# A change to a kernel

A Trainium2 kernel in raw Bass. Each change is traced through the code before it is run; then its result is given, and at the end why.

## The inputs

From the reference program:

~~~python
D_MODEL = 1024
BATCH = 1
SEQ = 512
DEPTH = 2
N_EVEN = (DEPTH + 1) // 2
N_ODD = DEPTH // 2
ALPHA = (2 * DEPTH) ** 0.25
BETA = (8 * DEPTH) ** -0.25
LN_EPS = 1e-5
SC_WIDTH = D_MODEL
SC_KERNEL = 3
SSM_INNER = D_MODEL
SSM_HEADDIM = 64
SSM_HEADS = SSM_INNER // SSM_HEADDIM
SSM_GROUPS = 2
SSM_STATE = 128
SSM_CONV = 4
SSM_CHUNK = 128
SSM_XBC = SSM_INNER + 2 * SSM_GROUPS * SSM_STATE
MIX0_IN = 3 * SC_WIDTH + SSM_INNER + SSM_XBC + SSM_HEADS
MIX0_OUT = SC_WIDTH + SSM_INNER
FOX_HEADS = 16
FOX_HEADDIM = D_MODEL // FOX_HEADS
FOX_WIDTH = FOX_HEADS * FOX_HEADDIM
FOX_IN = 3 * FOX_WIDTH + FOX_HEADS
FOX_BLOCK = 128
D_FF = 2816
FFN_KERNEL = 3
DEPTH_2 = 1
HEAD_DIM = 64
DIFF_HEADS = 8
DIFF_VDIM = 2 * HEAD_DIM
NSA_HEADS = 16
NSA_GROUPS = 4
NSA_HPG = NSA_HEADS // NSA_GROUPS
CMP_BLOCK = 32
CMP_STRIDE = 16
CMP_HIDDEN = 256
SEL_BLOCK = 64
SEL_TOP = 16
WINDOW = 512
FORCED_SCORE = 1e4
D_FF_2 = 4 * D_MODEL
ROPE_THETA = 10000.0
EPS = 1e-6
Q_BLOCK = 128
def setup_inputs(seed=0):
    out = dict(first_inputs(seed))
    for name, value in second_inputs(seed + 1).items():
        if name != "x":
            out[name + "_2"] = value
    return out
def setup_inputs(seed=0):
    import zlib
    import numpy as np
    out = dict(_drawn_inputs(seed))
    spreads = {}
    factors = {'ssm_conv_b': 5.913,
     'ssm_d': 2.97,
     'ssm_norm_g': 8.0,
     'ffn_conv_b': 8.0,
     'ln_mix_g_2': 3.545,
     'diff_q_norm_g_2': 6.493,
     'diff_k_norm_g_2': 6.451,
     'diff_lambda_q1_2': 7.604,
     'diff_lambda_k1_2': 6.443,
     'diff_lambda_q2_2': 3.028,
     'diff_subln_g_2': 7.355,
     'nsa_q_norm_g_2': 8.0,
     'nsa_k_norm_g_2': 8.0,
     'cmp_pos_k_2': 8.0,
     'cmp_pos_v_2': 3.751,
     'ln_mlp_g_2': 3.297}
    for name, (base, spread) in spreads.items():
        noise = np.random.default_rng([zlib.crc32(name.encode()), seed]).standard_normal(out[name].shape)
        drawn = base * np.exp(spread * noise) if base else spread * noise
        out[name] = __import__('jax').numpy.asarray(drawn.astype(out[name].dtype))
    for name, factor in factors.items():
        out[name] = (out[name] * factor).astype(out[name].dtype)
    return out
~~~

## The kernel

This version passes the check below. Parts that the changes do not touch are left out, as marked.

~~~python
import math
from collections import namedtuple
from contextlib import ExitStack
import numpy as np
import concourse.bass as bass
from concourse import mybir
F32, F32R, BF16 = mybir.dt.float32, mybir.dt.float32r, mybir.dt.bfloat16
ALU = mybir.AluOpType
ACT = mybir.ActivationFunctionType
AX = mybir.AxisListType.X
P = 128
SEQ, DM = 512, 1024
NC_ = SEQ // P
KT = DM // P
# ... lines 15 to 17 left out
HEADS, HD = 16, 64
SCALE = HD ** -0.5
# ... lines 20 to 24 left out
CMP_BLOCK, CMP_STRIDE, CMP_HIDDEN = 32, 16, 256
NCMP = (SEQ - CMP_BLOCK) // CMP_STRIDE + 1
NSA_G = 4
# ... lines 28 to 31 left out
def build(nc, A, out):
# ... lines 33 to 35 left out
    def place(name, shape, dt=F32, at=None):
        size = int(np.prod(shape[1:])) * (2 if dt == BF16 else 4)
        if at is None:
            at = cursor[0]
            cursor[0] += (size + 31) // 32 * 32
        return nc.alloc_sbuf_tensor_at(name, shape, dt, offset=at)
# ... lines 42 to 54 left out
    IDF = place("IDF", [P, P])
    ONES = place("ONES", [P, P])
    IDB = place("IDB", [P, P], BF16)
    MROW = place("MROW", [P, P], BF16)
    MCOL = place("MCOL", [P, P], BF16)
# ... lines 60 to 62 left out
    BCP = place("BCP", [P, 768])
    narrow1 = cursor[0]
    SW = [(place("SWH1", [P, KT, 32], F32R), place("SWL1", [P, KT, 32], F32R)),
          (place("SWH2", [P, KT, 48], F32R), place("SWL2", [P, KT, 48], F32R))]
    TINY = place("TINY", [P, 512])
# ... lines 68 to 73 left out
    CPOS = place("CPOS", [P, 2, 16], at=narrow1 + 1024)
# ... lines 75 to 83 left out
    RAW = place("RAW", [P, 2, 1024])
# ... lines 85 to 91 left out
    def a_(name, kb, shape, dt=F32):
        size = int(np.prod(shape[1:])) * (2 if dt == BF16 else 4)
        assert arena + kb * 1024 + size <= nc.sbuf_usable_end, (name, (nc.sbuf_usable_end - arena) / 1024)
        return place(name, shape, dt, at=arena + int(kb * 1024))
    PS = ctx.enter_context(nc.psum_tensor("PS", [P, 8, 512], F32))
# ... lines 97 to 100 left out
    B_DTB, B_ALOG, B_D, B_BF = 0, 16, 32, 48
# ... lines 102 to 104 left out
    hi_ready, lo_ready, unit_done = sem("hi_ready"), sem("lo_ready"), sem("unit_done")
# ... lines 106 to 110 left out
    def lo(dve, b, U, i, u):
# ... lines 112 to 114 left out
    def mm3(pe, o, wh, wl, ah, al, first, last, rhs_is_weight=False):
# ... lines 116 to 171 left out
    def unit_tm(pe, b, U, i, u, banks, k0, before=None, tile_ready=None):
# ... lines 173 to 194 left out
    def kmajor_src(w, tile0=0):
        def src(i, u):
            return rows(w)[:, tile0:, :][:, ds(2 * i, 2), u * 512:(u + 1) * 512]
        return src
    def tm_src(w, col0):
        def src(i, u):
# ... lines 201 to 236 left out
    first, total = {}, 0
    for name, U, bodies, _ in STREAM:
        first[name] = total
# ... lines 240 to 310 left out
    def param_dma(sp):
        for g, r, src, n in PARAM_ROWS:
            sp.dma_start(PROW[r:r + n, g, :], src).then_inc(su.par, 16)
        sp.dma_start(SWR[:, :, 0:16], rows(w0)[:, :, 5632:5648]).then_inc(su.small, 16)
        sp.dma_start(SWR[:, :, 16:32], rows(wf)[:, :, 3072:3088]).then_inc(su.small, 16)
        sp.dma_start(SWR[:, :, 32:80], rows(w2)[:, :, 5632:5680]).then_inc(su.small, 16)
    def broadcast_dma(sp):
        for c, src, n in BCAST:
            sp.dma_start(BCP[:, c:c + n], src[0, :].partition_broadcast(P)).then_inc(su.bc, 16)
# ... lines 320 to 372 left out
    def setup_dve(dve):
        def low(f):
            dve.wait_ge(su.hi, f + 1)
            dve.tensor_tensor(XL[:, f, :], PS[:, 2 + f % 6, :], XH[:, f, :], ALU.subtract).then_inc(su.xl, 1)
        low(0)
        for u in range(2):
            dve.wait_ge(hi_ready, u + 1)
            dve.tensor_tensor(WL[:, u, :], RAW[:, u, :], WH[:, u, :], ALU.subtract).then_inc(lo_ready, 1)
# ... lines 381 to 395 left out
        for to, by in ((C_HG, C_LFG + 8), (C_HB, C_LFB + 8)):
# ... lines 397 to 402 left out
    def narrow_split_dve(dve):
        dve.wait_ge(su.sw, 2)
        dve.tensor_tensor(SW[0][1][:, :, :], SWR[:, :, 0:32], SW[0][0][:, :, :], ALU.subtract).then_inc(su.sw, 1)
        dve.tensor_tensor(SW[1][1][:, :, :], SWR[:, :, 32:80], SW[1][0][:, :, :], ALU.subtract).then_inc(su.sw, 1)
    YH = a_("YH", 0, [P, 16, SEQ], F32R)
    YL = a_("YL", 32, [P, 16, SEQ], F32R)
# ... lines 409 to 413 left out
    ACST = a_("ACST", 116.25, [HEADS, SEQ])
    norm_s = shared("norm", "sq ssq ev var std dg bc tmp hi xl stat root rst z turned y")
# ... lines 416 to 422 stand in the diff
    TT = a_("TT", 88, [P, 4, SEQ])
    GBA, GBB = a_("GBA", 109, [P, 2, DM]), a_("GBB", 100, [P, 2, DM])
# ... lines 425 to 427 left out
    def norm_turn():
        return turn(norm_s, stat=NC_, root=NC_, rst=NC_, z=NC_ + 1, turned=KT, tmp=KT, hi=KT, xl=KT)
    def factor_turn():
        return turn(norm_s, y=NC_, root=1, rst=1, dg=1, bc=1, ev=1, tmp=2 * KT)
# ... lines 432 to 436 left out
    def turn_tile(pe, s, src, f, chunks, free=None):
# ... lines 438 to 508 left out
    def high_parts_act(act, s, amid=None):
        for f in range(KT):
            if f == 5 and amid is not None:
                amid(act)
            act.wait_ge(s.tmp, s.at.tmp + f + 1)
            act.activation(XH[:, f, :], TT[:, f % 4, :], ACT.Copy).then_inc(s.hi, 1)
    def tiles_dve(dve, s, g, b, amid=None):
        for f in range(KT + 1):
            if f == 6 and amid is not None:
                amid(dve)
            if f < KT:
# ... lines 520 to 522 left out
                dve.tensor_scalar(TT[:, f % 4, :], PS[:, 4 + f % 4, :], PCOL[:, g + f:g + f + 1], PCOL[:, b + f:b + f + 1],
                                  ALU.mult, ALU.add).then_inc(s.tmp, 1)
            if f:
                k = f - 1
                dve.wait_ge(s.hi, s.at.hi + k + 1)
                dve.tensor_tensor(XL[:, k, :], TT[:, k % 4, :], XH[:, k, :], ALU.subtract).then_inc(s.xl, 1)
# ... lines 529 to 655 left out
    def ffn_up_dve(dve, l, s, rows_loaded):
# ... lines 657 to 660 left out
        def body(i, row=None, chunk=None):
            for u in range(4):
# ... lines 663 to 677 left out
                dve.scalar_tensor_tensor(out=UT[:, u, :], in0=UP[:, u, 2:2 + SEQ], scalar=tap[2],
                                         in1=UT[:, u, :], op0=ALU.mult, op1=ALU.add).then_inc(s.conv, 1)
                if u % 2:
                    dve.wait_ge(s.silu, s.at.silu + j + 3)
# ... lines 682 to 707 left out
    CY = a_("CY", 114.25, [P, SEQ])
    ZS = a_("ZS", 80, [P, 2, SEQ])
    GL = a_("GL", 88, [P, 7, SEQ])
    t64 = [TINY[:, 64 * k:64 * (k + 1)] for k in range(8)]
    def heads4(ap):
        return ap.rearrange("p (c h) -> p c h", c=NC_)
# ... lines 714 to 744 left out
    sd = sems("sd", "tr ev dt e w ln dta t1 scan t2 tot acs exps cb cbt bt xdec st h")
    V_, E_, W_, R_, Q_, LN_, DTA, DTV = t64
# ... lines 747 to 750 left out
    def xbc_pe(pe):
        for n in range(12):
# ... lines 753 to 766 left out
            if n == 6:
                pe.wait_ge(sd.dta, 1)
                for c in range(NC_):
                    last = pe.transpose(PS[0:16, 6, c * P:(c + 1) * P], DTA[:, c * 16:(c + 1) * 16], IDF[:, :])
                last.then_inc(sd.t1, 1)
                pe.matmul(PS[:, 7, 0:64], ONES[:, :], DTA, start=True, stop=True).then_inc(sd.tot, 1)
            if n == 8:
                pe.wait_ge(sd.scan, 1)
                for c in range(NC_):
                    last = pe.transpose(PS[:, 5, c * 16:(c + 1) * 16], ACST[0:16, c * P:(c + 1) * P], IDF[0:16, 0:16])
                last.then_inc(sd.t2, 1)
    def xbc_act(act):
        early_hi(act, first["xbc"], ex)
        for n in range(13):
            if n < 12:
                if n < 2:
                    rest_hi(act, first["xbc"], n)
                else:
                    hi(act, first["xbc"], 4, n // 4, n % 4)
# ... lines 786 to 791 stand in the diff
            if n == 4:
                act.wait_ge(sd.e, 1)
                act.activation(E_, V_, ACT.Abs)
                act.drain()
# ... lines 796 to 804 stand in the diff
    def xbc_dve(dve):
        dve.memset(XP[:, :, 0:3], 0.0)
        dve.drain().then_inc(xb.conv, 4)
        early_lo(dve, first["xbc"], ex)
        for n in range(12):
            if n < 2:
                rest_lo(dve, first["xbc"], n)
            else:
# ... lines 813 to 818 stand in the diff
            q = XQ[:, n % 4, :]
            tap = [PCOL[:, C_SSM + 12 * t + n:C_SSM + 12 * t + n + 1] for t in range(4)]
            dve.tensor_scalar(q, XP[:, n % 4, 0:SEQ], tap[0], PCOL[:, C_SSMB + n:C_SSMB + n + 1], ALU.mult, ALU.add)
            dve.drain()
            for t in (1, 2, 3):
                last = dve.scalar_tensor_tensor(out=q, in0=XP[:, n % 4, t:t + SEQ], scalar=tap[t], in1=q,
                                                op0=ALU.mult, op1=ALU.add)
# ... lines 826 to 828 left out
            if n == 2:
                narrow_dve(dve, nr[0], 4, 16, ACST)
                dve.wait_ge(su.bc, 16 * len(BCAST))
                for r in range(2):
                    dve.tensor_copy(DCOL[64 * r:64 * r + 64, :], BCP[64 * r:64 * r + 64, B_D + r:B_D + 16:2])
            if n == 3:
                dve.wait_ge(sd.dt, 1)
                dve.tensor_tensor(heads4(V_), heads4(PS[:, 5, 0:64]),
                                  BCP[:, B_DTB:B_DTB + 16].unsqueeze(1).to_broadcast([P, NC_, 16]), ALU.add)
                dve.drain().then_inc(sd.e, 1)
            if n == 4:
                dve.wait_ge(sd.w, 1)
# ... lines 841 to 855 stand in the diff
                                           0.0, ALU.mult, ALU.add)
                dve.drain().then_inc(sd.scan, 1)
# ... lines 858 to 869 left out
    N_GATE, N_Z, N_OUT = 24, 8, 8
    TURNS = {0: (0, 1, 2), 1: (3, 4), 2: (5, 6, 7), 3: (8, 9)}
    ga = sems("ga", "copied ch y hi lo")
    zg = sems("zg", "silu u")
    gn = [turn(norm_s, ev=1, sq=4, ssq=2, var=1, std=1, dg=1, bc=1, tmp=4, hi=4, xl=4) for _ in range(GROUPS)]
    def mixer_unit_pe(pe, n):
        if n < N_GATE:
# ... lines 877 to 879 left out
            else:
                pe.wait_ge((ga.copied, ga.ch, ga.y)[k], j)
            unit_fm(pe, first["gate"], 6, n // 6, n % 6, PS[:, k, :], XH, XL)
        elif n < N_GATE + N_Z:
            j = n - N_GATE
            if j < 2:
                pe.wait_ge((ga.copied, ga.ch)[j], KT)
            else:
                pe.wait_ge(zg.silu, j - 1)
            unit_fm(pe, first["z"], 2, j // 2, j % 2, PS[:, j % 2, :], XH, XL)
        else:
            half, i = divmod(n - N_GATE - N_Z, 4)
# ... lines 892 to 898 stand in the diff
            pe.wait_ge(lo_ready, first["out0a"] + 4 * half + i + 1)
            for k in range(2):
# ... lines 901 to 906 stand in the diff
    def mixer_pe(pe):
        for n in range(N_GATE + N_Z + N_OUT):
# ... lines 909 to 911 left out
            for t in TURNS.get(n, ()):
# ... lines 913 to 915 left out
                for c in range(NC_):
                    last = pe.transpose(PS[:, 3 + t % 4, c * P:(c + 1) * P], xbc_dst(t)[:, c * P:(c + 1) * P], IDF[:, :])
# ... lines 918 to 939 left out
            if 8 <= n < 24 and n % 2 == 0:
# ... lines 941 to 947 left out
                for hh in range(2):
                    half = slice(HD * hh, HD * hh + HD)
# ... lines 950 to 958 stand in the diff
                k = (n - 9) // 2
                pe.wait_ge(sh.m, k + 1)
# ... lines 961 to 987 left out
            if z in (6, 10):
                s = gn[z // 10]
                pe.wait_ge(s.dg, s.at.dg + 1)
                if z == 10:
                    pe.wait_ge(gn[0].tmp, gn[0].at.tmp + 4)
                pe.matmul(PS[:, 7, :], ONES[:, :], GL[:, 6, :], start=True, stop=True).then_inc(s.bc, 1)
    def mixer_stream(fn, e, n):
        if n < N_GATE:
            fn(e, first["gate"], 6, n // 6, n % 6)
        elif n < N_GATE + N_Z:
            fn(e, first["z"], 2, (n - N_GATE) // 2, n % 2)
        else:
            fn(e, first["out0a"], 4, (n - N_GATE - N_Z) // 4, n % 4)
# ... lines 1001 to 1010 stand in the diff
                    act.activation(BT[:, :, (t - 8) * P:(t - 7) * P], PS[:, 3 + t % 4, :].rearrange("p (c t) -> p c t", c=NC_),
                                   ACT.Copy).then_inc(sd.bt, 1)
# ... lines 1013 to 1016 left out
            if 9 <= n < 25 and n % 2 == 1:
# ... lines 1018 to 1021 left out
                for hh in range(2):
                    for c in range(NC_):
                        col = c * 16 + 2 * k + hh
                        last = act.activation(EM[:, hh, c * P:(c + 1) * P], PS[:, 3 + hh, c * P:(c + 1) * P], ACT.Exp,
# ... lines 1026 to 1031 stand in the diff
                act.wait_ge(zg.u, j + 1)
                if j >= 4:
                    act.wait_ge(gn[0].ssq, gn[0].at.ssq + (j - 4) // 2 + 1)
# ... lines 1035 to 1043 left out
            if z in (7, 11):
                s, g = gn[z // 11], z // 11
                for f in range(4):
                    act.wait_ge(s.tmp, s.at.tmp + f + 1)
# ... lines 1048 to 1059 stand in the diff
                act.activation(ZS[:, z % 2, :], PS[:, z % 2, :], ACT.Silu).then_inc(zg.silu, 1)
    def per_head(ap):
        return ap.unsqueeze(2).to_broadcast([P, HEADS, HD])
    def by_head(ap):
        return ap.rearrange("p (h d) -> p h d", h=HEADS)
    def head_columns_dve(dve):
        for r in range(4):
            q = slice(32 * r, 32 * r + 32)
            c = 32 * r + r // 2
            dve.tensor_copy(HSEL[q, :, r // 2], IDF[q, c:c + 16:2]).then_inc(sh.sel, 1)
    def pair_columns_dve(dve, k):
        if k >= 2:
            dve.wait_ge(sh.bc, k - 1)
        dve.tensor_copy(PSEL[:, k % 2, :].rearrange("p (a d) -> p a d", a=2),
                        HSEL[:, k, :].unsqueeze(2).to_broadcast([P, 2, HD])).then_inc(sh.sel, 1)
# ... lines 1075 to 1081 left out
    def state_dve(dve, c):
# ... lines 1083 to 1089 left out
        if c:
            dve.tensor_tensor(HS[:, c, :], HS[:, c, :], new, ALU.add)
        else:
            dve.tensor_copy(HS[:, c, :], new)
        dve.drain().then_inc(sd.h, 1)
    def mixer_dve(dve):
        dve.memset(CHP[:, 0:2], 0.0)
# ... lines 1097 to 1106 stand in the diff
                    dve.tensor_tensor(XDT[:, :, t * P:(t + 1) * P].rearrange("p c (h d) -> p c h d", h=2),
                                      PS[:, 3 + t % 4, :].rearrange("p (c h d) -> p c h d", c=NC_, h=2),
                                      heads4(DTV)[:, :, 2 * t:2 * t + 2].unsqueeze(3).to_broadcast([P, NC_, 2, HD]),
# ... lines 1110 to 1117 left out
            if 9 <= n < 25 and n % 2 == 1:
                k = (n - 9) // 2
                dve.wait_ge(sh.e, k + 1)
# ... lines 1121 to 1126 stand in the diff
                dve.wait_ge(sd.tr, 10 + k + 1)
                dve.tensor_tensor(YT[:, P:SEQ], PS[:, 6, P:SEQ], EAS[:, P:SEQ], ALU.mult)
                dve.scalar_tensor_tensor(out=y, in0=y, scalar=DCOL[:, k:k + 1], in1=PS[:, 5, :], op0=ALU.mult,
                                         op1=ALU.add)
                dve.drain().then_inc(sh.y, 1)
                dve.tensor_tensor(XSF[:, k, P:SEQ], XSF[:, k, P:SEQ], YT[:, P:SEQ], ALU.add)
                dve.drain()
            if z in (6, 10):
# ... lines 1135 to 1138 left out
                dve.tensor_tensor(GL[:, 6, :].rearrange("p (c t) -> p c t", c=NC_),
                                  IDF[:, :].unsqueeze(1).to_broadcast([P, NC_, P]),
                                  GL[:, 5, 4:4 + NC_].unsqueeze(2).to_broadcast([P, NC_, P]), ALU.mult).then_inc(s.dg, 1)
            if z in (7, 11):
                s, g = gn[z // 11], z // 11
                dve.wait_ge(s.bc, s.at.bc + 1)
                for f in range(4):
                    q = 4 * g + f
                    dve.tensor_tensor(XSF[:, q, :], XSF[:, q, :], PS[:, 7, :], ALU.mult).then_inc(s.tmp, 1)
                dve.drain()
                for f in range(4):
                    q = 4 * g + f
                    dve.wait_ge(s.hi, s.at.hi + f + 1)
                    dve.scalar_tensor_tensor(out=YL[:, 8 + q, :], in0=XSF[:, q, :], scalar=PCOL[:, C_NG + q:C_NG + q + 1],
                                             in1=YH[:, 8 + q, :], op0=ALU.mult, op1=ALU.subtract).then_inc(s.xl, 1)
            mixer_stream(lo, dve, n)
            if 6 <= n < 22 and n % 2 == 0:
                pair_columns_dve(dve, (n - 6) // 2)
            if n < N_GATE and n % 3 == 1:
                j = n // 3
                dve.wait_ge(ga.copied, j + 1)
# ... lines 1160 to 1165 stand in the diff
                for t in (1, 2):
# ... lines 1167 to 1174 stand in the diff
                dve.tensor_tensor(CY[:, :], CT[:, :], PS[:, 2, :], ALU.mult).then_inc(ga.y, 1)
            if 0 <= z < KT:
                dve.wait_ge(zg.silu, z + 1)
                dve.tensor_tensor(XSF[:, z, :], XSF[:, z, :], ZS[:, z % 2, :], ALU.mult).then_inc(zg.u, 1)
# ... lines 1179 to 1190 left out
    def tm_copies(act, name, s, dst, q):
        act.wait_ge(unit_done, first[name] + 4 * q + 4)
        for c in range(NC_):
            act.activation(dst[:, c, 512 * q:512 * q + 512], PS[:, 4 * (q % 2) + c, :], ACT.Copy).then_inc(s.left, 1)
    def tm_act(act, name, s, dst, beside=None):
# ... lines 1196 to 1202 left out
    def foxqk_pe(pe):
        name, s = "foxqk", fq
        def body(i):
            if at_start(i, 0):
                unit_pair(pe, first[name], (PS[:, 0, :], PS[:, 1, :]), tiles_pe(pe, n1, X))
            else:
                for u in range(2):
                    pe.wait_ge(s.left, s.at.left + 2 * i + u + 1)
                    unit_fm(pe, first[name], 2, i, u, PS[:, u, :], XH, XL)
                    if isinstance(i, int) and u == 0:
                        narrow_turn_pe(pe, nr[1], 4, 16, NCUM).then_inc(fg.f, 1)
# ... lines 1214 to 1227 left out
        chunk, at = PTAT[b]
# ... lines 1229 to 1238 left out
        for hh in range(2):
# ... lines 1240 to 1266 left out
        for hh, b, at in CHUNKS[chunk]:
# ... lines 1268 to 1304 left out
    def pair_exps_act(act, s, t, sub, Px, chunks=5):
# ... lines 1306 to 1403 left out
    fg = sems("fg", "f w ln sp t1")
    fa = pair_turn(KT)
    def foxqk_act(act):
        def step(i, u):
            ring_step(hi, act, "foxqk", i, u)
            act.wait_ge(unit_done, first["foxqk"] + 2 * i + u + 1)
        for i in range(4):
            for u in range(2):
                step(i, u)
                act.activation(QT[:, 2 * i + u, :], PS[:, u, :], ACT.Copy, scale=SCALE).then_inc(fq.left, 1)
                if (i, u) == (1, 1):
                    act.wait_ge(fg.w, 1)
                    act.activation(E_, V_, ACT.Abs)
                    act.drain()
                    act.activation(E_, E_, ACT.Exp, scale=-1.0).then_inc(fg.ln, 1)
                elif (i, u) == (2, 1):
                    act.wait_ge(fg.w, 2)
                    act.activation(LN_, W_, ACT.Ln).then_inc(fg.ln, 1)
# ... lines 1422 to 1428 left out
    def foxqk_stage_dve(dve):
        def body(i):
            for u in range(2):
# ... lines 1432 to 1441 left out
                elif n == 2:
                    dve.wait_ge(fg.f, 1)
                    dve.tensor_tensor(heads4(V_), heads4(PS[:, 5, 0:64]),
                                      BCP[:, B_BF:B_BF + 16].unsqueeze(1).to_broadcast([P, NC_, 16]), ALU.add)
                    dve.drain()
                    dve.tensor_scalar(V_, V_, -1.0, None, ALU.mult)
                    dve.drain().then_inc(fg.w, 1)
                elif n == 4:
                    dve.wait_ge(fg.ln, 1)
                    softplus_dve_b(dve, V_, E_, W_, R_, Q_)
                    dve.drain().then_inc(fg.w, 1)
                elif n == 6:
                    dve.wait_ge(fg.ln, 2)
# ... lines 1455 to 1467 stand in the diff
                pair_scores_pe(pe, fa, 0, sub, *fox_operands)
        elif n == 7:
            pair_scores_pe(pe, fa, 0, 2, *fox_operands)
    def fox_begin_act(act, n):
        if n == 5:
            for sub in range(2):
                pair_exps_act(act, fa, 0, sub, PB)
        elif n == 6:
# ... lines 1476 to 1482 stand in the diff
        dve.tensor_tensor_scan(NCUM[:, :], ONE16[:, :], PS[0:16, 5, :], 0.0, ALU.mult, ALU.add)
        dve.drain()
        for r in (0, HD):
            dve.tensor_copy(NC2[r:r + 16, :], NCUM[:, :])
        dve.drain()
        for r in (0, HD):
            dve.tensor_tensor(NC2[r + 32:r + 48, :], NCUM[:, :], NC2[0:16, :], ALU.subtract)
        for r in range(4):
            q = slice(32 * r, 32 * r + 32)
# ... lines 1492 to 1500 stand in the diff
                    pair_weights_dve(dve, fa, 0, sub)
            elif n == 6:
                pair_maxima_dve(dve, fa, 0, 2)
                pair_weights_dve(dve, fa, 0, 2)
# ... lines 1505 to 1535 left out
    def rope_chunk(dve, t, out_, nh, RAB, c, ss, TMP):
        h = HD // 2
        tmp = TMP[:, 0:nh * HD].rearrange("p (h d) -> p h d", h=nh)
        dve.tensor_tensor(t, t, ss.unsqueeze(2).to_broadcast([P, nh, HD]), ALU.mult)
        dve.drain()
        for a, b in ((0, h), (h, 0)):
            dve.tensor_tensor(tmp[:, :, a:a + h], t[:, :, b:b + h],
                              RAB[:, c, 1, a:a + h].unsqueeze(1).to_broadcast([P, nh, h]), ALU.mult)
        dve.drain()
        dve.tensor_tensor(t, t, RAB[:, c, 0, :].unsqueeze(1).to_broadcast([P, nh, HD]), ALU.mult)
        dve.drain()
        if len(out_.shape) == 4:
            t, tmp = (a.unsqueeze(2).to_broadcast([P, nh, 2, HD]) for a in (t, tmp))
        dve.tensor_tensor(out_, t, tmp, ALU.add)
        dve.drain()
    def head_ss_chunk(dve, t, ss, TMP):
        _, nh, w = t.shape
        tmp = TMP[:, 0:nh * w].rearrange("p (h d) -> p h d", h=nh)
        dve.tensor_tensor(tmp, t, t, ALU.mult)
        dve.drain()
        dve.tensor_reduce(ss, tmp, AX, ALU.add)
        dve.drain()
# ... lines 1558 to 1561 left out
    def per(ap, n):
        return ap.rearrange("p (h d) -> p h d", h=n)
    TQ = a_("TQ", 0, [P, NC_, DM])
    TK = a_("TK", 16, [P, NC_, DM])
    DV = a_("DV", 32, [P, NC_, DM])
    DQF = a_("DQF", 48, [P, KT, SEQ])
    DKF = a_("DKF", 64, [P, KT, SEQ])
# ... lines 1569 to 1584 left out
    def dturn_pe(pe, tiles, bank):
        for k in tiles:
            src, f = (TQ, k) if k < KT else (TK, k - KT)
# ... lines 1588 to 1590 left out
    def dturned_act(act, tiles, bank):
        for k in tiles:
            dst, f, scale = (DQF, k, SCALE) if k < KT else (DKF, k - KT, 1.0)
            act.wait_ge(rd.tr, rd.at.tr + k + 1)
            act.activation(dst[:, f, :], PS[:, bank + f % 4, :], ACT.Copy, scale=scale).then_inc(rd.ev, 1)
# ... lines 1596 to 1621 left out
    def dproj_act(act):
        load_table(act, TABD)
        for n in range(24):
# ... lines 1625 to 1630 left out
            elif u == 3:
                dst = (TQ, TK, DV)[body // 2]
# ... lines 1633 to 1661 left out
    def dss_dve(dve, halves):
        for h in halves:
            t, ss, _ = dhalf(h)
# ... lines 1665 to 1669 left out
    def drope_dve(dve, h):
        t, ss, c = dhalf(h)
# ... lines 1672 to 1725 left out
        for b, at in DCHUNKS[chunk]:
# ... lines 1727 to 1832 left out
    KN = [a_("KSN", 56, [P, NC_, NSA_G * HD]), a_("KWN", 60, [P, NC_, NSA_G * HD])]
    KS2 = a_("KS2", 8, [P, NC_, NSA_G, 2, HD])
    KW2 = [a_("KW2A", 32, [P, 2, NSA_G, 2, HD]), a_("KW2B", 56, [P, 2, NSA_G, 2, HD])]
# ... lines 1836 to 1838 left out
    TABN, RABN, TMPN = a_("TABN", 72, [P, NC_, 2, HD]), a_("RABN", 74, [P, NC_, 2, HD]), a_("TMPN", 76, [P, DM])
    CW = [a_("CWK", 40, [P, 16, CMP_HIDDEN]), a_("CWV", 56, [P, 16, CMP_HIDDEN])]
    GFM = a_("GFM", 80, [P, SEQ])
    KC2 = a_("KC2", 80, [P, NSA_G, SEQ])
    CKT = a_("CKT", 80, [P, 4, 2, HD])
    RABKN = [a_("RABKS", 82, [P, NC_, 2, HD]), a_("RABKW", 84, [P, NC_, 2, HD])]
    CMASK = a_("CMASK", 86, [P, NC_, 32])
    RH = a_("RH", 24, [P, 16, P])
# ... lines 1847 to 1854 left out
    def keys_twice(b, c):
        return KW2[c // 2][:, c % 2, :, :, :] if b else KS2[:, c, :, :, :]
    lf = turn(left_s, left=20)
    sl, rq, rk = turn(rope_s, ss=1, rt=1), turn(rope_s, tab=1, ss=2, rt=2, rope=8, tr=8, ev=8), \
# ... lines 1859 to 1920 left out
    def cscores_pe(pe, groups):
        for g in groups:
            for k in range(2 * NC_):
                qb, j = divmod(k, 2)
                for r in range(2):
                    half = slice(r * HD, (r + 1) * HD)
# ... lines 1927 to 2048 left out
    def cmp_shift_act(act, n, groups):
        for g in groups:
            half, bank = slice((g % 2) * HD, (g % 2 + 1) * HD), 2 * n + g // 2
# ... lines 2052 to 2065 left out
    def mix2_act(act):
        mix2_dma(act)
        for n in range(STEPS2):
# ... lines 2069 to 2076 left out
            if n == 6:
                act.wait_ge(r0.bc, r0.at.bc + 1)
                act.activation(TOKEN_ROW[:, :], PS[:, 3, :], ACT.Copy).then_inc(r0.ev, 1)
# ... lines 2080 to 2086 left out
            elif n == 4:
                act.wait_ge(sl.ss, sl.at.ss + 1)
                act.activation(TINY[:, 224:256], TINY[:, 192:224], ACT.Sqrt, bias=EPS[:, 1:2], scale=1.0 / P).then_inc(sl.rt, 1)
# ... lines 2090 to 2114 left out
            elif n == 18:
                act.wait_ge(cm.ss, 1)
# ... lines 2117 to 2124 left out
            elif n == 21:
                act.wait_ge(cm.kt, 1)
                act.activation(KCF[:, :, :], PS[:, 0, 0:P].rearrange("p (g n) -> p g n", g=NSA_G), ACT.Copy).then_inc(cm.kcf, 1)
# ... lines 2128 to 2151 left out
    def subln_dve(dve, step):
        def head(c):
            return per(OD[:, c, :], 8)
        if step < NC_:
            head_ss_chunk(dve, head(step), TINY[:, 192 + 8 * step:200 + 8 * step], TMPN)
            if step == NC_ - 1:
                dve.drain().then_inc(sl.ss, 1)
# ... lines 2159 to 2168 left out
    def query_half(h):
        body, c = divmod(h, NC_)
        return per(TQ[:, c, 512 * body:512 * body + 512], 8), TINY[:, 64 * body + 8 * c:64 * body + 8 * c + 8], c
    def query_ss_dve(dve, halves):
        for h in halves:
            t, ss, _ = query_half(h)
            head_ss_chunk(dve, t, ss, TMPN)
    def query_rope_dve(dve, h):
        t, ss, c = query_half(h)
        rope_chunk(dve, t, t, 8, RABN, c, ss, TMPN)
        dve.drain().then_inc(rq.rope, 1)
    def rope_inverse_dve(dve, s, k, c0, n):
        dve.wait_ge(s.rt, s.at.rt + k + 1)
# ... lines 2182 to 2205 stand in the diff
        dve.tensor_copy(CKT[:, 0, 0, :], PS[:, 1, 0:HD])
        dve.drain()
        dve.tensor_tensor(CKT[:, 0, 1, :], CKT[:, 0, 0, :], CKT[:, 0, 0, :], ALU.mult)
        dve.drain()
        dve.tensor_reduce(LAM[:, 6:7], CKT[:, 0, 1, :], AX, ALU.add).then_inc(cm.ss, 1)
# ... lines 2211 to 2250 left out
    def cweights_dve(dve):
        total, inv, scale = (TINY[:, 256 + k * NCH:256 + (k + 1) * NCH] for k in (1, 2, 3))
        dve.wait_ge(ca.ex, NSA_G)
# ... lines 2254 to 2269 left out
    def mix2_dve(dve):
        for n in range(STEPS2):
            if GA < n < GB and n % 2:
                jj = (n - GA) // 2
                dve.wait_ge(unit_done, b2 + n + 1)
                dve.tensor_tensor(GD[:, jj, :], PS[:, 5 + 2 * (jj % 2), :], TOKEN_ROW[:, :], ALU.mult).then_inc(r0.tmp, 1)
            elif n >= GC:
                dve.wait_ge(unit_done, b2 + n + 1)
                dve.tensor_tensor(SGN[:, n - GC, :], PS[:, gate2_bank(n - GC), :], TOKEN_ROW[:, :], ALU.mult).then_inc(r0.tmp, 1)
            lo(dve, b2, 0, 0, n)
            if n == 4:
                dve.tensor_tensor(TOKEN_ROW[:, :].rearrange("p (c t) -> p c t", c=NC_),
                                  IDF[:, :].unsqueeze(1).to_broadcast([P, NC_, P]),
                                  BY_ROOT.unsqueeze(2).to_broadcast([P, NC_, P]), ALU.mult).then_inc(r0.dg, 1)
            if n == STEPS2 - 2:
                for sub in range(2):
                    pair_maxima_dve(dve, na, 0, sub)
            jj = (n - GA) // 2 - 1
# ... lines 2288 to 2294 stand in the diff
                subln_dve(dve, n)
            if n == 1:
                narrow_dve(dve, nr[2], 4, 48, GFM)
            elif 8 <= n <= 11:
                for f in ((0, 1, 2), (3, 4, 5), (6, 7), ())[n - 8]:
                    dve.wait_ge(sp2.hi, f + 1)
                    dve.scalar_tensor_tensor(out=YDL[:, f, :], in0=PS[:, 4 + f % 4, :], scalar=PCOL[:, C_SUB:C_SUB + 1],
                                             in1=YDH[:, f, :], op0=ALU.mult, op1=ALU.subtract).then_inc(sp2.lo, 1)
# ... lines 2303 to 2305 left out
                if n == 11:
                    dve.drain().then_inc(rq.ss, 1)
# ... lines 2308 to 2318 left out
            elif n == 18:
                cmp_key_ss_dve(dve)
                query_ss_dve(dve, (6, 7))
                dve.drain().then_inc(rq.ss, 1)
# ... lines 2323 to 2338 left out
            elif n == 34:
                cweights_dve(dve)
# ... lines 2341 to 2359 stand in the diff
        pool.wait_ge(sp2.tr, KT)
        pool.memset(RH[:, :, :], 0.0)
# ... lines 2362 to 2366 left out
        rope_tables_pool(pool, RABKN[0], TABN, B_GAIN["ks"], rk.tab)
        rope_tables_pool(pool, RABKN[1], TABN, B_GAIN["kw"], rk.tab)
# ... lines 2369 to 2407 left out
    mg = sems("mg", "free y hi lo")
# ... lines 2409 to 2425 left out
    def merge_dve(dve):
        early_lo(dve, first["merge"], em)
        for jj in range(KT):
# ... lines 2429 to 2432 left out
            dve.wait_ge(unit_done, first["merge"] + jj + 1)
            dve.tensor_tensor(MT[:, jj % 2, :], SGN[:, jj, :], PS[:, jj, :], ALU.mult).then_inc(mg.free, 1)
            dve.drain()
            dve.tensor_tensor(MT[:, jj % 2, :], MT[:, jj % 2, :], GD[:, jj, :], ALU.add).then_inc(mg.y, 1)
            dve.wait_ge(mg.hi, jj + 1)
            dve.tensor_tensor(MXL[:, jj, :], MT[:, jj % 2, :], MXH[:, jj, :], ALU.subtract).then_inc(mg.lo, 1)
# ... lines 2439 to 2442 left out
    def mlp_up(name, s, bank, after=None, free=None, added=None, beside=None):
# ... lines 2444 to 2454 left out
        def f_act(act):
            act.drain().then_inc(s.relu, 2)
            def body(i):
                for u in range(2):
                    ring_step(hi, act, name, i, u)
                    act.wait_ge(unit_done, first[name] + 2 * i + u + 1)
# ... lines 2461 to 2637 left out
    def _(sp):
        x_part(sp, 0, 0, su.xa)
        for name, U, bodies, src in STREAM:
            b = first[name]
            def body(i, tail=False):
                for u in range(U):
# ... lines 2644 to 2656 left out
                    dst = RAW[:, slot, :].rearrange("p (k c) -> p k c", k=s.shape[1])
# ... lines 2658 to 2695 left out
def constants():
    half = HD // 2
# ... lines 2698 to 2719 left out
~~~

## The check

Each version is built for the chip and then run in the instruction-level simulator with its race detector on. The run must end, and the outputs must be finite and agree with the reference within bounds. A version can fail by a data race, a semaphore race, a deadlock, NaN or inf, wrong values, a read of memory that it has not written, or a refusal by the build. The simulator fills memory that was never written with NaN and refuses most reads of bytes that still belong to an earlier tile.

## Change 1, to the kernel above

~~~diff
--- before.py
+++ after.py
@@ -416,7 +416,7 @@
     STAT = a_("STAT", 120, [P, 96])
     BN = STAT[:, 0:48].rearrange("p (c u k) -> p c u k", c=NC_, u=2)
     MEAN = STAT[:, 48:56].rearrange("p (c k) -> p c k", c=NC_)
-    TOKEN_ROW = a_("TOKEN_ROW", 78, [P, SEQ])
+    TOKEN_ROW = place("TOKEN_ROW", [P, SEQ], at=narrow1 + 2048)
     SDEV, RSTD, SHIFT = STAT[:, 56:60], STAT[:, 60:64], STAT[:, 64:68]
     SQSUM, ROOT, BY_ROOT, BY_TOKEN = STAT[:, 68:72], STAT[:, 72:76], STAT[:, 76:80], STAT[:, 80:84]
     SPARE = STAT[:, 84:88]
@@ -786,6 +786,9 @@
                 act.wait_ge(unit_done, first["xbc"] + n + 1)
                 act.wait_ge(xb.conv, n + 1 if n < 4 else n - 3 + 4)
                 act.activation(XP[:, n % 4, 3:3 + SEQ], PS[:, n % 4, :], ACT.Copy).then_inc(xb.copied, 1)
+            if n == 5:
+                act.wait_ge(sd.ln, 1)
+                act.activation(LN_, W_, ACT.Ln).then_inc(sd.ln, 1)
             if n >= 1:
                 act.wait_ge(xb.conv, 4 + n)
                 act.activation(xbc_dst(n - 1), XQ[:, (n - 1) % 4, :], ACT.Silu).then_inc(xb.free, 1)
@@ -796,9 +799,6 @@
                 act.activation(E_, E_, ACT.Exp, scale=-1.0)
                 act.activation(BCP[:, 752:768], BCP[:, B_ALOG:B_ALOG + 16], ACT.Exp)
                 act.drain().then_inc(sd.w, 1)
-            if n == 5:
-                act.wait_ge(sd.ln, 1)
-                act.activation(LN_, W_, ACT.Ln).then_inc(sd.ln, 1)
             if n == 10:
                 act.wait_ge(sd.acs, 1)
                 act.activation(DEC[:, 0:2, :], DEC[:, 0:2, :], ACT.Exp).then_inc(sd.exps, 1)
@@ -813,6 +813,14 @@
                 lo(dve, first["xbc"], 4, n // 4, n % 4)
             if n == 0:
                 params_dve(dve)
+            if n == 5:
+                dve.wait_ge(sd.ln, 2)
+                dve.tensor_tensor(DTV, R_, LN_, ALU.add)
+                dve.drain()
+                dve.scalar_tensor_tensor(out=heads4(DTA), in0=heads4(DTV), scalar=-1.0,
+                                         in1=BCP[:, B_ALOG:B_ALOG + 16].unsqueeze(1).to_broadcast([P, NC_, 16]),
+                                         op0=ALU.mult, op1=ALU.mult)
+                dve.drain().then_inc(sd.dta, 1)
             dve.wait_ge(xb.copied, n + 1)
             if n >= 4:
                 dve.wait_ge(xb.free, n - 3)
@@ -841,15 +849,7 @@
                 dve.tensor_copy(BCP[:, B_ALOG:B_ALOG + 16], BCP[:, 752:768])
                 softplus_dve_b(dve, V_, E_, W_, R_, Q_)
                 dve.drain().then_inc(sd.ln, 1)
-            if n == 5:
-                dve.wait_ge(sd.ln, 2)
-                dve.tensor_tensor(DTV, R_, LN_, ALU.add)
-                dve.drain()
-                dve.scalar_tensor_tensor(out=heads4(DTA), in0=heads4(DTV), scalar=-1.0,
-                                         in1=BCP[:, B_ALOG:B_ALOG + 16].unsqueeze(1).to_broadcast([P, NC_, 16]),
-                                         op0=ALU.mult, op1=ALU.mult)
-                dve.drain().then_inc(sd.dta, 1)
-            if n == 7:
+            if n == 6:
                 dve.wait_ge(sd.t1, 1)
                 for c in range(NC_):
                     dve.tensor_tensor_scan(ACST[0:16, c * P:(c + 1) * P], ONES[0:16, :], PS[0:16, 6, c * P:(c + 1) * P],
@@ -892,7 +892,7 @@
             if i == 0 and half == 0:
                 pe.wait_ge(ga.hi, KT)
                 pe.wait_ge(ga.lo, KT)
-                pe.wait_ge(zg.silu, KT)
+                pe.wait_ge(zg.silu, KT - 1)
             if i == 0 and half == 1:
                 pe.wait_ge(gn[1].tmp, gn[1].at.tmp + 4)
             slot = i % 2
@@ -901,6 +901,8 @@
                 for c in range(NC_):
                     w = slice(k * 512, (k + 1) * 512)
                     t = slice(c * P, (c + 1) * P)
+                    if half == 0 and i == 0 and k == 0 and c == 1:
+                        pe.wait_ge(zg.silu, KT)
                     last = mm3(pe, PS[:, bank_of(0, half, c), :], WH[:, slot, w], WL[:, slot, w], YH[:, 2 * i + k, t],
                                YL[:, 2 * i + k, t], i == 0 and k == 0, False, rhs_is_weight=True)
             last.then_inc(unit_done, 1)
@@ -950,9 +952,8 @@
                     pe.matmul(PS[:, 3 + hh, :], HSEL[half, k, hh:hh + 1].to_broadcast([HD, P]), AC2[half, :],
                               start=True, stop=False)
                 for hh in range(2):
-                    for c in range(NC_):
-                        pe.matmul(PS[:, 3 + hh, c * P:(c + 1) * P], IDB[:, :], MCOL[:, :], start=False,
-                                  stop=c == NC_ - 1)
+                    pe.matmul(PS[:, 3 + hh, :], IDB[:, :], MCOL[:, :].unsqueeze(1).to_broadcast([P, NC_, P]), start=False,
+                              stop=True)
                 pe.wait_ge(sh.sel, 5 + k + 1)
                 pe.matmul(PS[:, 7, P:SEQ], PSEL[:, k % 2, :], AC2[:, P:SEQ], start=True, stop=True).then_inc(sh.bc, 1)
             if 8 <= n < 24 and n % 2 == 1:
@@ -1001,10 +1002,6 @@
     def mixer_act(act):
         for n in range(N_GATE + N_Z + N_OUT):
             z = n - N_GATE
-            if n and n % 3 == 0 and n <= N_GATE:
-                j = n // 3 - 1
-                act.wait_ge(ga.y, j + 1)
-                act.activation(YH[:, j, :], CY[:, :], ACT.Copy).then_inc(ga.hi, 1)
             if n == 4:
                 for t in (8, 9):
                     act.wait_ge(sd.tr, t + 1)
@@ -1026,6 +1023,10 @@
                                               bias=DEC[:, 2, col:col + 1])
                 act.wait_ge(sh.y, k)
                 act.activation(EAS[:, P:SEQ], PS[:, 7, P:SEQ], ACT.Exp).then_inc(sh.e, 1)
+            if n and n % 3 == 0 and n <= N_GATE:
+                j = n // 3 - 1
+                act.wait_ge(ga.y, j + 1)
+                act.activation(YH[:, j, :], CY[:, :], ACT.Copy).then_inc(ga.hi, 1)
             if 1 <= z <= KT:
                 j = z - 1
                 s = gn[j // 4]
@@ -1048,12 +1049,17 @@
                     q = 4 * g + f
                     act.activation(YH[:, 8 + q, :], XSF[:, q, :], ACT.Copy,
                                    scale=PCOL[:, C_NG + q:C_NG + q + 1]).then_inc(s.hi, 1)
+            if z == KT - 1:
+                act.wait_ge(unit_done, first["z"] + z + 1)
+                if z >= 2:
+                    act.wait_ge(zg.u, z - 1)
+                act.activation(ZS[:, z % 2, :], PS[:, z % 2, :], ACT.Silu).then_inc(zg.silu, 1)
             mixer_stream(hi, act, n)
             if n < N_GATE and n % 3 == 0:
                 act.wait_ge(unit_done, first["gate"] + n + 1)
                 act.wait_ge(ga.ch, n // 3)
                 act.activation(CSB[:, :], PS[:, 0, :], ACT.Copy).then_inc(ga.copied, 1)
-            if 0 <= z < KT:
+            if 0 <= z < KT - 1:
                 act.wait_ge(unit_done, first["z"] + z + 1)
                 if z >= 2:
                     act.wait_ge(zg.u, z - 1)
@@ -1097,10 +1103,6 @@
         dve.wait_ge(sd.exps, 1)
         for n in range(N_GATE + N_Z + N_OUT):
             z = n - N_GATE
-            if n and n % 3 == 0 and n <= N_GATE:
-                j = n // 3 - 1
-                dve.wait_ge(ga.hi, j + 1)
-                dve.tensor_tensor(YL[:, j, :], CY[:, :], YH[:, j, :], ALU.subtract).then_inc(ga.lo, 1)
             for t in TURNS.get(n - 1, ()):
                 if t < KT:
                     dve.wait_ge(sd.tr, t + 1)
@@ -1121,6 +1123,10 @@
                 for hh in range(2):
                     last = dve.tensor_tensor(EM[:, hh, :], EM[:, hh, :], CBT[:, k // 4, :], ALU.mult)
                 last.then_inc(sh.m, 1)
+            if n and n % 3 == 0 and n <= N_GATE:
+                j = n // 3 - 1
+                dve.wait_ge(ga.hi, j + 1)
+                dve.tensor_tensor(YL[:, j, :], CY[:, :], YH[:, j, :], ALU.subtract).then_inc(ga.lo, 1)
             if 10 <= n < 26 and n % 2 == 0:
                 k = (n - 10) // 2
                 y = XSF[:, k, :]
@@ -1160,6 +1166,8 @@
                 dve.wait_ge(unit_done, first["gate"] + n + 1)
                 dve.tensor_tensor(CHP[:, 2:2 + SEQ], CSB[:, :], PS[:, 1, :], ALU.mult)
                 dve.drain().then_inc(ga.ch, 1)
+            if n < N_GATE and n % 3 == 2:
+                j = n // 3
                 tap = [PCOL[:, C_SC + 8 * t + j:C_SC + 8 * t + j + 1] for t in range(3)]
                 dve.tensor_scalar(CT[:, :], CHP[:, 0:SEQ], tap[0], None, ALU.mult)
                 dve.drain()
@@ -1167,8 +1175,6 @@
                     dve.scalar_tensor_tensor(out=CT[:, :], in0=CHP[:, t:t + SEQ], scalar=tap[t], in1=CT[:, :],
                                              op0=ALU.mult, op1=ALU.add)
                     dve.drain()
-            if n < N_GATE and n % 3 == 2:
-                j = n // 3
                 dve.wait_ge(unit_done, first["gate"] + n + 1)
                 if j:
                     dve.wait_ge(ga.hi, j)
@@ -1455,13 +1461,14 @@
                     dve.tensor_tensor(DTA, R_, LN_, ALU.add).then_inc(fg.sp, 1)
         loop(dve, "foxqk", body, peel=4)
     def foxv_stage_pe(pe):
-        pe.wait_ge(fg.sp, 1)
-        for c in range(NC_):
-            last = pe.transpose(PS[0:16, 5, c * P:(c + 1) * P], DTA[:, c * 16:(c + 1) * 16], IDF[:, :])
-        last.then_inc(fg.t1, 1)
         tm_pe(pe, "foxv", fv, "fm", None, fox_begin_pe)
     def fox_begin_pe(pe, n):
-        if n == 6:
+        if n == 1:
+            pe.wait_ge(fg.sp, 1)
+            for c in range(NC_):
+                last = pe.transpose(PS[0:16, 5, c * P:(c + 1) * P], DTA[:, c * 16:(c + 1) * 16], IDF[:, :])
+            last.then_inc(fg.t1, 1)
+        elif n == 6:
             pe.wait_ge(fg.sp, 2)
             pe.wait_ge(fv.left, fv.at.left + 4)
             for sub in range(2):
@@ -1476,7 +1483,7 @@
             pair_exps_act(act, fa, 0, 2, PB)
     def foxv_stage_act(act):
         tm_act(act, "foxv", fv, VT, fox_begin_act)
-    def foxv_stage_dve(dve):
+    def forget_sums_dve(dve):
         dve.memset(ONE16[:, :], 1.0)
         dve.drain()
         dve.wait_ge(fg.t1, 1)
@@ -1492,9 +1499,12 @@
             c = 32 * r + r // 2
             dve.tensor_copy(SEL[q, :, :], IDF[q, c:c + 16:2].unsqueeze(2).to_broadcast([32, KT, P]))
         dve.drain().then_inc(fg.sp, 1)
+    def foxv_stage_dve(dve):
         for n in range(8):
             ring_step(lo, dve, "foxv", n // 4, n % 4)
-            if n == 5:
+            if n == 0:
+                forget_sums_dve(dve)
+            elif n == 5:
                 for sub in range(2):
                     pair_maxima_dve(dve, fa, 0, sub)
                 for sub in range(2):
@@ -2182,24 +2192,40 @@
         dve.reciprocal(TINY[:, c0:c0 + n], TINY[:, c0 + n:c0 + 2 * n])
         dve.drain()
     def keys_ss_dve(dve, b):
-        for c in range(NC_):
-            head_ss_chunk(dve, per(KN[b][:, c, :], 4), TINY[:, 128 + 32 * b + 4 * c:132 + 32 * b + 4 * c], TMPN)
+        head_ss_chunk(dve, KN[b][:, :, :].rearrange("p c (g d) -> p (c g) d", g=NSA_G),
+                      TINY[:, 128 + 32 * b:144 + 32 * b], TMPN)
         dve.drain().then_inc(rk.ss, 1)
-    def keys_rope_dve(dve, b, chunks):
-        for c in chunks:
-            t = per(KN[b][:, c, :], 4)
-            rope_chunk(dve, t, keys_twice(b, c), 4, RABKN[b], c, TINY[:, 128 + 32 * b + 4 * c:132 + 32 * b + 4 * c], TMPN)
-            dve.drain().then_inc(rk.rope, 1)
+    def keys_rope_dve(dve, b, c):
+        h, n = HD // 2, 2 * NSA_G
+        t, tmp = KN[b][:, c:c + 2, :], TMPN[:, 0:n * HD].rearrange("p (c w) -> p c w", c=2)
+        t_by_head, tmp_by_head = (a.rearrange("p c (g d) -> p (c g) d", g=NSA_G) for a in (t, tmp))
+        t_by_chunk, tmp_by_chunk = (a.rearrange("p c (g d) -> p c g d", g=NSA_G) for a in (t, tmp))
+        ss = TINY[:, 128 + 32 * b + 4 * c:136 + 32 * b + 4 * c]
+        dve.tensor_tensor(t_by_head, t_by_head, ss.unsqueeze(2).to_broadcast([P, n, HD]), ALU.mult)
+        dve.drain()
+        for a, f in ((0, h), (h, 0)):
+            dve.tensor_tensor(tmp_by_chunk[:, :, :, a:a + h], t_by_chunk[:, :, :, f:f + h],
+                              RABKN[b][:, c:c + 2, 1, a:a + h].unsqueeze(2).to_broadcast([P, 2, NSA_G, h]), ALU.mult)
+        dve.drain()
+        dve.tensor_tensor(t_by_chunk, t_by_chunk, RABKN[b][:, c:c + 2, 0, :].unsqueeze(2).to_broadcast([P, 2, NSA_G, HD]),
+                          ALU.mult)
+        dve.drain()
+        twice = (KW2[c // 2][:, :, :, :, :] if b else KS2[:, c:c + 2, :, :, :]).rearrange("p c g a d -> p (c g) a d")
+        dve.tensor_tensor(twice, t_by_head.unsqueeze(2).to_broadcast([P, n, 2, HD]),
+                          tmp_by_head.unsqueeze(2).to_broadcast([P, n, 2, HD]), ALU.add)
+        dve.drain().then_inc(rk.rope, 2)
     def cmp_blocks_dve(dve, n):
         dve.wait_ge(cm.kc2, n + 1)
         if n:
             dve.wait_ge(cm.hid, 1)
         else:
             dve.wait_ge(cm.rz, 1)
-        for k in range(16):
-            dst = RH[:, k, :].rearrange("p (g n) -> p g n", g=NSA_G)[:, :, 0:NCMP]
-            src = KC2[:, :, 2 * k:2 * k + CMP_STRIDE * (NCMP - 1) + 1:CMP_STRIDE]
-            dve.tensor_scalar(dst, src, CPOS[:, n, k:k + 1], None, ALU.add)
+        src = KC2[:, :, :].rearrange("p g (n k two) -> p k g n two", k=8, two=2)
+        for k in range(2):
+            dst = RH[:, 8 * k:8 * k + 8, :].rearrange("p k (g n) -> p k g n", g=NSA_G)[:, :, :, 0:NCMP]
+            dve.tensor_tensor(dst, src[:, :, :, k:k + NCMP, 0],
+                              CPOS[:, n, 8 * k:8 * k + 8].unsqueeze(2).unsqueeze(3).to_broadcast([P, 8, NSA_G, NCMP]),
+                              ALU.add)
         dve.drain().then_inc(cm.rh, 1)
     def cmp_key_ss_dve(dve):
         dve.wait_ge(cm.out, 1)
@@ -2288,7 +2314,7 @@
             if n % 2 == 0 and 0 <= jj < KT:
                 dve.wait_ge(gd.sig, jj + 1)
                 dve.tensor_tensor(GD[:, jj, :], GD[:, jj, :], PS[:, 4 + 2 * (jj % 2), :], ALU.mult).then_inc(gd.y, 1)
-            if n == 3:
+            if n == 2:
                 dve.wait_ge(cm.pos, 1)
                 dve.tensor_copy(CPOS[:, :, :], PS[:, 6, 0:32].rearrange("p (n k) -> p n k", n=2)).then_inc(cm.cpos, 1)
             if n < 2 * NC_:
@@ -2341,19 +2367,18 @@
             elif n == 35:
                 dve.wait_ge(rk.tab, rk.at.tab + 2)
                 rope_inverse_dve(dve, rk, 0, 128, 16)
-                keys_rope_dve(dve, 0, (0, 1))
+                keys_rope_dve(dve, 0, 0)
             elif n == 36:
                 cscale_dve(dve)
             elif n == 37:
-                keys_rope_dve(dve, 0, (2, 3))
+                keys_rope_dve(dve, 0, 2)
             elif n == 38:
                 left_of(dve, 3, 4)
                 keys_ss_dve(dve, 1)
+                rope_inverse_dve(dve, rk, 1, 160, 16)
+                keys_rope_dve(dve, 1, 0)
             elif n == 39:
-                rope_inverse_dve(dve, rk, 1, 160, 16)
-                keys_rope_dve(dve, 1, (0, 1))
-            elif n == 40:
-                keys_rope_dve(dve, 1, (2, 3))
+                keys_rope_dve(dve, 1, 2)
     def mix2_pool(pool):
         pool.wait_ge(tabs, 32)
         rope_tables_pool(pool, RABN, TABN, B_GAIN["nq"], rq.tab)
~~~

### Trace

1. Hunks in order.
- `TOKEN_ROW` goes from arena 78 KB to `narrow1 + 2048`.
- xbc: the `Ln` goes ahead of the Silu at n=5. `DTV`/`DTA` go ahead of the taps at n=5. The scan goes from n=7 to n=6.
- out0a: the `zg.silu` wait is split into KT-1, then KT before c=1.
- Mask matmul: four 128-column matmuls become one of 512.
- ACT/DVE `YH`/`YL` work goes behind the exp and `EM` blocks.
- The Silu of z=7 goes ahead of `mixer_stream(hi)`.
- The `CT` taps go from n%3==1 to n%3==2.
- fox: the bank-5 transposes go into n==1 and the forget sums into DVE n==0.
- keys: one `head_ss_chunk` over 16 heads, and rope over two chunks. `cmp_blocks_dve` becomes two instructions.
- The CPOS copy goes to n=2. The window rope goes to n=38 and n=39.

2. `TOKEN_ROW` bytes. From narrow1, SWH1 is 0..1024, SWL1 1024..2048, SWH2 2048..3584, SWL2 3584..5120 and TINY follows. The new row is 2048..4096, over SWH2 and part of SWL2; CPOS is 1024..1152 and stays clear. Can PE still be reading SW[1]? DVE runs `narrow_dve(dve, nr[2], 4, 48, GFM)` at n=1, which takes the narrow product, and writes `TOKEN_ROW` at n=4. The helper's wait is left out, but its data cannot exist before the matmuls end. ACT's write follows `r0.bc`. Other placements in this area are left out.

3. Why the old place would not do: TMPN is 76..80 KB, and 16*64 floats now fill all of it, where 8 heads filled 76..78. The old row at 78 would be overwritten while the gates still read it. At the new address that overlap is gone. TABN 72..74, RABN 74..76 and GFM 80 do not meet TMPN.

4. xbc waits. DVE n=4: taps, wait `sd.w` 1, softplus, `sd.ln`=1. ACT n=5: copy of unit 5, wait `sd.ln` 1, Ln, `sd.ln`=2, then Silu of tile 4 with conv 9, already given by DVE n=4. DVE n=5: lo, wait `sd.ln` 2, `DTA`, drain, `sd.dta`=1. It needs nothing that ACT does after the Ln. PE n=6 waits `sd.dta` 1, transposes to bank 6, `sd.t1`=1; DVE n=6 scans bank 6 after that wait. PE's next printed write is bank 7, another bank. ACST's earlier contents were transposed before `sd.dt`, waited at DVE n=3.

5. Silu of z=7 before `hi(31)`: is this a deadlock, ACT waiting for unit 31 before making its weights? The hi body is left out. In `mix2_dve`, `dve.wait_ge(unit_done, b2 + n + 1)` stands before `lo(dve, b2, 0, 0, n)` in passing code, and `setup_dve` primes two slots. So step n prepares unit n+2, and unit 31's weights come from step 29. The Silu's other wait, `zg.u` 6, comes from DVE n=29. DVE n=31 waits `hi_ready` in lo and then `zg.silu` 8, both given in ACT's n=31. No cycle.

6. PE n=32 waits `zg.silu` 7, so bank 0 (z=6) is read. Before c=1 it waits 8, which frees bank 1 (z=7). This needs `bank_of(0,0,0)` to be other than 1; its definition is left out, but `tm_copies` uses `4 * (q % 2) + c`, which gives bank c. ACT reaches Silu 7 needing unit 31, issued before. At z=7 ACT first serves `gn[0].tmp`, which hangs on PE's `s.bc` at n=30. That chain does not need PE n=32.

7. Mask matmul: the moving operand is [P,4,128] with step 0, 512 columns, bf16; the output is one 2 KiB bank. That is within the limits of one bank and 512 moving columns. The earlier matmul with start=True wrote all 512 columns, so start=False adds to them. The same value reaches each column. A 3-D moving operand beside a 2-D output has equal counts; whether the builder compares dimensions is not printed.

8. `YH`/`YL` order, n=9: PE n=8 gives `sh.bc`. ACT exps wait `sh.y` 0 and give `sh.e`=1, then YH[2] waits `ga.y` 3 from DVE n=8. DVE n=9: `EM`, `sh.m`=1, then YL[2] waits `ga.hi` 3. PE n=9 waits `sh.m` 1 only after unit 9. n=15: `sh.y` 3 comes from DVE n=14. n=24: YH[7] waits `ga.y` 8 from DVE n=23. CY is rewritten at n=11 after `ga.hi` 3, and DVE's own YL read came at n=9, ahead of DVE's drains after the `CT` taps. It holds.

9. `CT` taps: CHP is written at n%3==1 and drained, read at n%3==2, rewritten at the next n%3==1, all on DVE. `j` and `tap` are defined in the new block. Each accumulation has its drain.

10. Fox: PE writes bank 5 at n=1. By `tm_copies`, units 0..3 use banks 0..3 and units 4..7 banks 4..7. DVE n=0 does lo (for unit 2), then waits `fg.t1`. PE's n=1 needs only units 0 and 1, prepared by foxqk's last steps. Unit 4 needs lo from DVE n=2, behind the scan's drain, so bank 5 is ordered. `fg.sp` 2 arrives before PE n=6 asks.

11. Keys: `KN` strides 256 and 64 merge into 16 heads. TINY 128+32b..144+32b is the same four groups of four. Rope operands have three free dimensions; `KS2` strides 512 and 128 merge. `RABKN[b][:, c:c+2, 1, a:a+h]` pairs chunk with chunk and the halves swap as in `rope_chunk`. `rk.rope` rises by 2 twice, total 4 as before. KW2B 56..60 overwrites KN[0] at n=39, after n=37 read it; KN[1] is 60..64.

12. `rope_inverse_dve(dve, rk, 1, ...)` now waits within n=38. Could ACT need DVE n=39 before giving that root? lo(38) has already run, so PE can reach unit 40 and ACT's hi steps 38 and 39 are not starved. The ACT lines for the root are left out. At n=2 the `cm.pos` wait is similar: lo(2) precedes it, so PE can reach unit 4.

13. Blocks: element 16n+2k'+two; with n from k to k+30 it is 16m+2(8k+k'), the old index for k=0..15. The top n is 31, inside 32. Destination [P,8,4,31], CPOS broadcast to the same. CPOS is copied on DVE long before, and the `cm.kc2` and RH waits stay.

14. Weighing: no printed line gives a fault. The riskiest new access is `TOKEN_ROW` over the w2 narrow weights, closed by `narrow_dve` at n=1 before the write at n=4; next is the n=38 wait on an ACT step not printed. The forecast is a pass, with a hang at n=38 as the main alternative.

Verdict before the run: it passes the check (chance of passing: 80 in 100).

### Result

The version passed the check. It also gave the right result on a Trainium2 chip.

## Why change 1 passed

A near version read memory that it had not written, or went out of bounds:

~~~text
RuntimeError: Attempt to read data for sbuf tensor TOKEN_ROW_92 (id: 49) accessed memory that's potentially conflicting with
  - TMPN_157 (line 41, 
~~~

From that version to this one:

~~~diff
--- before.py
+++ after.py
@@ -417,5 +417,5 @@
     BN = STAT[:, 0:48].rearrange("p (c u k) -> p c u k", c=NC_, u=2)
     MEAN = STAT[:, 48:56].rearrange("p (c k) -> p c k", c=NC_)
-    TOKEN_ROW = a_("TOKEN_ROW", 78, [P, SEQ])
+    TOKEN_ROW = place("TOKEN_ROW", [P, SEQ], at=narrow1 + 2048)
     SDEV, RSTD, SHIFT = STAT[:, 56:60], STAT[:, 60:64], STAT[:, 64:68]
     SQSUM, ROOT, BY_ROOT, BY_TOKEN = STAT[:, 68:72], STAT[:, 72:76], STAT[:, 76:80], STAT[:, 80:84]
~~~

The easiest place to break was the widened key sum of squares. `head_ss_chunk` forms `tmp = TMPN[:, 0:nh * w]`. The old key call passed 4 heads of 64, 256 floats or 1 KB. The new one merges `(c g)` into 16 heads, 1024 floats or 4 KB, so it writes all of `TMPN`, 76 to 80 KB in the arena. The old `TOKEN_ROW` at 78 KB is 2 KB long and shares 78 to 80 with it, while the gate multiplies still read it.

The near version differs only in that placement. Its message names a read of `TOKEN_ROW` against bytes last owned by `TMPN`. The writer is likely `keys_ss_dve` and the reader a later gate multiply; the message as printed does not name the instructions.

`place("TOKEN_ROW", [P, SEQ], at=narrow1 + 2048)` keeps them apart. The row covers 2048 to 4096, over `SWH2` (2048 to 3584) and 512 bytes of `SWL2`. Those weights feed the 48-column narrow product, which DVE takes at n=1; the row is first written at n=4. `CPOS`, at 1024 to 1152, stays clear.

The deciding rule, one live owner per byte, comes from the message and the stated check; the sizes come from the code.

The trace in hindsight. The forecast was right. Step 3 decided it, naming the very overlap that the near version's message reports, and step 2 closed the new address. One comparison in step 3 is false for the changed call: "where 8 heads filled 76..78". The old key call had 4 heads, 76 to 77 KB; 8 heads is the query call. The other byte, bank and semaphore counts recount correctly. Left-out lines carried the narrow product's wait (2), `ACST`'s earlier use (4), the weight lead (5), `bank_of` (6), unit 9's order (8) and ACT's root at n=38 (12). The pass shows no build refusal of the operand in step 7 and no hang at n=38; the chip result was right too.

To carry over. When a call that writes a shared scratch tile is widened, recompute the bytes it now covers, list every buffer placed inside them that is still to be read, and for a moved buffer check the last reader of its new bytes.
